# A change to a kernel

A Trainium2 kernel in Tile. Each change is traced through the code before it is run; then its result is given, and at the end why.

## The inputs

From the reference program:

~~~python
D_MODEL = 1024
BATCH = 1
SEQ = 128
DEPTH = 1
DEC_BATCH = 1
DEC_SEQ = 1024
PAST_LEN = 128
GRID_W = 64
HEAD_DIM = 64
N_HEADS_A = 8
N_KV_A = 2
N_HEADS_B = 8
N_KV_B = 2
WIDTH_A = N_HEADS_A * HEAD_DIM
WIDTH_B = N_HEADS_B * HEAD_DIM
MIX_WIDTH = WIDTH_A + WIDTH_B
KV_W_A = N_KV_A * HEAD_DIM
KV_W_B = N_KV_B * HEAD_DIM
SPLIT_SIZES = (WIDTH_A, KV_W_A, KV_W_A, WIDTH_A, WIDTH_B, KV_W_B, KV_W_B, WIDTH_B)
SPLIT_IDX = tuple(int(v) for v in np.cumsum(SPLIT_SIZES)[:-1])
IN_WIDTH = int(sum(SPLIT_SIZES))
Q_BLOCK = 128
WINDOW = 128
ROPE_THETA = 10000.0
EPS = 1e-6
NEG_INF = -1e30
kernel_name = "hybrid_parallel_gqa_window_diffusion_step"
_drawn_inputs = setup_inputs
def setup_inputs(seed: int = 0) -> dict:
    key = jax.random.key(seed)
    ks = jax.random.split(key, 20)
    f32 = jnp.float32
    nrm = lambda k, shape, s: jax.random.normal(k, shape, f32) * s
    return {
        "x_prompt": nrm(ks[0], (BATCH, SEQ, D_MODEL), 1.0),
        "x_sample": nrm(ks[1], (DEC_BATCH, DEC_SEQ, D_MODEL), 1.0),
        "cache_k_a": nrm(ks[2], (DEC_BATCH, DEPTH, PAST_LEN, N_KV_A, HEAD_DIM), 1.0),
        "cache_v_a": nrm(ks[3], (DEC_BATCH, DEPTH, PAST_LEN, N_KV_A, HEAD_DIM), 1.0),
        "cache_k_b": nrm(ks[4], (DEC_BATCH, DEPTH, PAST_LEN, N_KV_B, HEAD_DIM), 1.0),
        "cache_v_b": nrm(ks[5], (DEC_BATCH, DEPTH, PAST_LEN, N_KV_B, HEAD_DIM), 1.0),
        "c": nrm(ks[6], (DEC_BATCH, D_MODEL), 1.0),
        "c_ctx": nrm(ks[7], (D_MODEL,), 1.0),
        "w_mod": nrm(ks[8], (DEPTH, D_MODEL, 3 * D_MODEL), 0.02),
        "b_mod": nrm(ks[9], (DEPTH, 3 * D_MODEL), 0.02),
        "norm_gain": 1.0 + nrm(ks[10], (DEPTH, D_MODEL), 0.02),
        "w_in": nrm(ks[11], (DEPTH, D_MODEL, IN_WIDTH), D_MODEL ** -0.5),
        "qn_a": 1.0 + nrm(ks[12], (DEPTH, HEAD_DIM), 0.02),
        "kn_a": 1.0 + nrm(ks[13], (DEPTH, HEAD_DIM), 0.02),
        "qn_b": 1.0 + nrm(ks[14], (DEPTH, HEAD_DIM), 0.02),
        "kn_b": 1.0 + nrm(ks[15], (DEPTH, HEAD_DIM), 0.02),
        "sink_b": nrm(ks[16], (DEPTH, N_HEADS_B), 0.5),
        "w_out": nrm(ks[17], (DEPTH, MIX_WIDTH, D_MODEL), MIX_WIDTH ** -0.5),
    }
def setup_inputs(seed=0):
    import zlib
    import numpy as np
    out = dict(_drawn_inputs(seed))
    spreads = {}
    factors = {'cache_k_a': 8.0,
     'cache_v_a': 8.0,
     'cache_k_b': 7.668,
     'cache_v_b': 6.31,
     'norm_gain': 3.059,
     'qn_a': 8.0,
     'kn_a': 2.791,
     'qn_b': 8.0,
     'kn_b': 3.039,
     'sink_b': 8.0}
    for name, (base, spread) in spreads.items():
        noise = np.random.default_rng([zlib.crc32(name.encode()), seed]).standard_normal(out[name].shape)
        drawn = base * np.exp(spread * noise) if base else spread * noise
        out[name] = __import__('jax').numpy.asarray(drawn.astype(out[name].dtype))
    for name, factor in factors.items():
        out[name] = (out[name] * factor).astype(out[name].dtype)
    return out
~~~

## The kernel

This version passes the check below. Parts that the changes do not touch are left out, as marked.

~~~python
from contextlib import ExitStack
import numpy as np
import concourse.bass as bass
import concourse.tile as tile
from concourse import mybir
from concourse._compat import with_exitstack
F32 = mybir.dt.float32
F32R = mybir.dt.float32r
BF16 = mybir.dt.bfloat16
AF = mybir.ActivationFunctionType
ALU = mybir.AluOpType
AX = mybir.AxisListType
PSUM = bass.MemoryType.PSUM
DRAM = bass.MemoryType.DRAM
P = 128
D = 1024
KT = D // P
HD = 64
NT = 9
TOK = NT * P
NL = 8
GRID_W = 64
THETA = 10000.0
EPS = 1e-6
NEG = -1e30
CQ = {0: 0, 1: 1280}
CG = {0: 768, 1: 2048}
CKV = {0: 512, 1: 1792}
WRAW = 3
PROMPT_AT = 32
KS = (0, 1, 4, 5, 2, 3, 6, 7)
PL_DVE = (4,)
LAG = 3
LEAD = 4
EARLY = (0, 2)
LOADED = 4
NAT_AT = (0, 1, 2, 3)
NAT_FIRST = (0, 1, 2, 3)
MX_AT = (-4, -3, -2, -2, -1, 4, 5, 5, 7, 7, 8, 8)
MX_FIRST = (0, 1, 2, 2, 3, 4, 4, 5, 6, 6, 7, 8)
PH_DVE = 0
MX_END = 10
SPLIT_LAG = 2
WO_LATE = {12: 8, 13: 9, 11: 21, 14: 22, 15: 23}
WO_STEPS = ((0, 4, 4), (1, 5, 5), (2, 6), (3, 7), (4, 8, 6), (5, 9), (6, 11), (7, 12, 10), (8, 13), (9, 14), (10, 16))
# ... lines 46 to 55 stand in the diff
POOL_LO = ("gb",)
NOG = 5
PES = 3
GATE_LATE = 2
END_AT = (1, 4, 6, 9)
PROMPT_END = (2, 4, 5, 7)
QTS = 5
PROMPT_LEAD = 4
EX_AT = (2, 2, 5)
ROWS_AT = (1, 1, 4, 6)
KV_ORDER = [0] + list(range(1, NT))
GATE_AT = (3, 7)
QUERY_LAST = (0, 1, 2, 4)
CACHE_AT = 8
VC_AT = 6
ONES_AT = 14
KEY_AT = (1, 3, 4)
AHEAD = 3
THIRDS = [(0, 512), (512, 768), (768, TOK)]
GROUP = (1, 2, 4)
def place(t):
    return (t - 1) % NT
def in_order(tc, engines=None):
    last = {}
    for ins in tc.nc.cur_bb.bb.instructions:
        e = ins.engine
        if engines is not None and e not in engines:
            continue
        if e in last:
            tc.add_manual_dep(ins, last[e].name,
                              mybir.DependencyInfo(mybir.DependencyClass.NoSync, mybir.DependencyReason.DATA),
                              reason="in_order")
        last[e] = ins
@with_exitstack
def hybrid_step(ctx, tc, x_prompt, x_sample, cache_k_a, cache_v_a, cache_k_b, cache_v_b,
                cols, w_mod_ss, w_mod_g, b_mod, w_in, qn_a, kn_a, qn_b, kn_b, sink_b, w_out,
                k_ident, k_cos, k_sin, k_mask,
                y_prompt, y_sample, new_k_a, new_v_a, new_k_b, new_v_b):
    nc = tc.nc
    x_tile = [x_prompt[0]] + [x_sample[0, P * i : P * i + P, :] for i in range(NL)]
    y_tile = [y_prompt[0]] + [y_sample[0, P * i : P * i + P, :] for i in range(NL)]
    w_in, w_out = w_in[0], w_out[0]
    dram = ctx.enter_context(tc.tile_pool(name="dram", bufs=1, space=DRAM))
    q_dram = [[dram.tile([P, 1024], F32, name=f"qd{t}_{m}") for m in range(2)] for t in range(NT)]
    g_dram = dram.tile([16 * HD, TOK], F32, name="gd")
    gate_row = dram.tile([2, D], F32, name="gate_row")
    r_dram = [dram.tile([4, P], F32, name=f"rd{i}") for i in range(2 * NL)]
    agenda = {}
    now = [0]
    def later(n, f):
        agenda.setdefault(now[0] + n, []).append(f)
    def tick():
        now[0] += 1
        for f in agenda.pop(now[0], ()):
            f()
    ps = ctx.enter_context(tc.tile_pool(name="ps", bufs=1, space=PSUM))
    BANKS = {"A": 2, "B": 2, "C": 2, "D": 1, "E": 1}
    turn = {"mm": 0, "tr": 0}
    mm_tags = ["BAAB"]
    def bank(tag, name):
        return ps.tile([P, 512], F32, tag=tag, name=name, bufs=BANKS[tag])
    def bank_mm(name):
        turn["mm"] += 1
        return bank(mm_tags[0][turn["mm"] % len(mm_tags[0])], name)
    def bank_tr(name):
        turn["tr"] += 1
        return bank("DE"[turn["tr"] % 2], name)
    cst = ctx.enter_context(tc.tile_pool(name="cst", bufs=1))
    ident_r = cst.tile([P, P], F32R, name="ident_r")
    ident_b = cst.tile([P, P], BF16, name="ident_b")
    few = ctx.enter_context(tc.tile_pool(name="few", bufs=1, side="right"))
    sink = few.tile([P, 8], F32, name="sink")
    nsink = few.tile([P, 8], F32, name="nsink")
    mhalf = few.tile([P, 8], F32, name="mhalf")
    nc.vector.memset(mhalf, -0.5)
    m_nat = [few.tile([P, 4], F32R, name=f"m_nat{i}") for i in range(2)]
    diag = few.tile([4, 4], F32, name="diag")
    few.tile([P, 8], F32, name="pad0")
    def rsqrt_mean(pool, ss, n, width, name):
        ms = pool.tile([P, width], F32, tag="ms", name=f"ms_{name}")
        nc.vector.tensor_scalar(ms, ss, 1.0 / n, EPS, op0=ALU.mult, op1=ALU.add)
        r = pool.tile([P, width], F32, tag="rs", name=f"rs_{name}")
        nc.gpsimd.tensor_tensor(r, ms, mhalf[:, :width], op=ALU.pow)
        return r
    p1 = ExitStack()
    hp = ctx.enter_context(tc.tile_pool(name="hT", bufs=1))
    h_tile = {}
    for i, (a, b) in enumerate(THIRDS):
        for lo in range(2):
            for c in range(0, KT, GROUP[i]):
                h_tile[lo, i, c] = hp.tile([P, GROUP[i], b - a], F32R, tag=f"h{lo}{i}{c}", name=f"h{lo}_{i}_{c}")
    def h_at(lo, i, k, to):
        c = k - k % GROUP[i]
        return h_tile[lo, i, c][:, k - c, to]
    def third(ts):
        for i, (a, b) in enumerate(THIRDS):
            if a <= ts.start and ts.stop <= b:
                return i, slice(ts.start - a, ts.stop - a)
    sm = p1.enter_context(tc.tile_pool(name="sm", bufs=1))
    gain4 = sm.tile([P, 4, HD], F32, name="gain4")
    gsw4 = sm.tile([P, 4, HD], F32, name="gsw4")
    a_mod = sm.tile([P, KT, 2], F32, name="a_mod")
    b_col = sm.tile([P, KT, 2], F32, name="b_col")
    silc = sm.tile([P, 16], F32, name="silc")
    sm.tile([P, 16], F32, name="pad1")
    wrp = p1.enter_context(tc.tile_pool(name="wr", bufs=WRAW))
    wp = p1.enter_context(tc.tile_pool(name="w", bufs=8))
    class Weights:
        def __init__(self, cols, tag):
            self.pools = [(wrp, WRAW)] * KT
            self.cols, self.tag, self.hi, self.lo, self.raw = cols, tag, [], [], []
        def load(self):
            k = len(self.raw)
            if k == KT:
                return
            pool, bufs = self.pools[k]
            raw = pool.tile([P, 512], F32, tag="raw", name=f"raw{self.tag}_{k}", bufs=bufs)
            o = 0
            for c0, n in self.cols:
                nc.sync.dma_start(raw[:, o : o + n], w_in[P * k : P * k + P, c0 : c0 + n])
                o += n
            self.raw.append(raw)
# ... lines 178 to 189 stand in the diff
            self.load()
    W_QA = Weights([(CQ[0], 512)], "qa")
    W_QB = Weights([(CQ[1], 512)], "qb")
    W_GA = Weights([(CG[0], 512)], "ga")
    W_KV = Weights([(CKV[0], 256), (CKV[1], 256)], "kv")
    W_GB = Weights([(CG[1], 512)], "gb")
    def project(out, w, t, k):
        i, tok = third(slice(P * place(t), P * place(t) + P))
        nc.tensor.matmul(out, h_at(0, i, k, tok), w.hi[k], start=(k == 0), stop=False)
        nc.tensor.matmul(out, h_at(0, i, k, tok), w.lo[k], start=False, stop=False)
        nc.tensor.matmul(out, h_at(1, i, k, tok), w.hi[k], start=False, stop=(k == KT - 1))
    def gate_products(out, w, ch, ts, k, first=True, last=True, part=None):
        cs = slice(P * ch, P * ch + P)
        if part != 1:
            gate_high(out, w, cs, ts, k, first)
        if part != 0:
            i, to = third(ts)
            nc.tensor.matmul(out, w.hi[k][:, cs], h_at(1, i, k, to), start=False, stop=(k == KT - 1 and last))
    def gate_high(out, w, cs, ts, k, first):
        i, to = third(ts)
        nc.tensor.matmul(out, w.hi[k][:, cs], h_at(0, i, k, to), start=(k == 0 and first), stop=False)
        nc.tensor.matmul(out, w.lo[k][:, cs], h_at(0, i, k, to), start=False, stop=False)
    beside = [0.0, 0.0, []]
    def block(out, mm, nxt, end):
        for half in range(2):
            tick()
            for k in range(4 * half, 4 * half + 4):
                mm(k)
                if end and k >= SPLIT_LAG:
                    nxt.split()
                beside[0] += beside[1]
                while beside[0] >= 1.0 and beside[2]:
                    beside[0] -= 1.0
                    beside[2].pop(0)()
        if end:
            for k in range(SPLIT_LAG):
                nxt.split()
    sg_tile = []
    def put_gates(pg, m, ch, ts):
        n = ts.stop - ts.start
        sg = sg_tile[-1](f"sg{m}_{ch}_{ts.start}")[:, 0:n]
        nc.scalar.activation(sg, pg, AF.Silu)
        r0 = 512 * m + P * ch
        (nc.scalar, nc.sync)[m].dma_start(g_dram[r0 : r0 + P, ts], sg)
    def put_pair(pg, ch):
        sg = sg_tile[-1](f"sgp{ch}")
        nc.scalar.activation(sg, pg, AF.Silu)
        nc.scalar.dma_start(g_dram[P * ch : P * ch + 2 * P, 512:768].rearrange("(c p) n -> p c n", p=P),
                            sg.rearrange("p (c n) -> p c n", c=2))
    def gates(w, m, nxt, thirds):
        pieces = [(ch, slice(a, b)) for a, b in thirds for ch in range(4)]
        for ch, ts in pieces:
            pg = bank_mm(f"pg{m}_{ch}_{ts.start}")[:, 0 : ts.stop - ts.start]
            block(pg, lambda k: gate_products(pg, w, ch, ts, k), nxt, nxt and (ch, ts) == pieces[-1])
            later(1, lambda pg=pg, ch=ch, ts=ts: put_gates(pg, m, ch, ts))
            yield
    FIRST = [1, 2, 3, 4, 5, 6]
    with tc.tile_pool(name="st", bufs=2, side="right") as st:
        ident = st.tile([P, P], F32, name="ident", bufs=1)
        nc.sync.dma_start(ident, k_ident)
        nc.vector.tensor_copy(ident_r, ident)
        nc.vector.tensor_copy(ident_b, ident)
        nc.gpsimd.tensor_copy(diag, ident[0:4, 0:4])
        colt = st.tile([P, 48], F32, name="colt", bufs=1)
        nc.sync.dma_start(colt, cols)
        st.tile([P, 16], F32, name="pad3", bufs=1)
        def group_sum(out, eye):
            nc.vector.tensor_tensor(out, eye[:, 0:2], eye[:, 32:34], op=ALU.add)
            for a in (64, 96):
                nc.vector.tensor_tensor(out, out, eye[:, a : a + 2], op=ALU.add)
        wm = []
        def load_wm(j):
            w = st.tile([P, KT, 2, P], F32, tag="wm", name=f"wm{j}", bufs=3)
            nc.sync.dma_start(w, w_mod_ss[j])
            wm.append(w)
        nc.scalar.activation(silc, colt[:, 0:16], AF.Silu)
        bsc1 = st.tile([P, 8], F32, name="bsc1", bufs=1)
        st.tile([P, 24], F32, name="pad4", bufs=1)
        nc.vector.tensor_scalar(bsc1, colt[:, 32:40], 1.0, None, op0=ALU.add)
        sil2 = silc.rearrange("p (c k) -> p k c", c=2)
        sil32 = st.tile([P, KT, 32], F32, name="sil32", bufs=1)
        nc.gpsimd.memset(sil32, 0.0)
        nc.vector.tensor_copy(sil32[:, :, 0:2], sil2)
        mrows, pmod = {}, {}
        def modulate_rows(j):
            pm = pmod[j] = bank_tr(f"pm{j}")
            for k in range(KT):
                a = 32 * (k % 4)
                nc.tensor.matmul(pm[a : a + 32, 0:256], sil32[:, k, :], wm[j][:, k].rearrange("p s n -> p (s n)"),
                                 start=(k < 4), stop=(k >= 4), tile_position=(0, a))
            mrows[j] = st.tile([P, 256], F32, tag="mrows", name=f"mrows{j}")
            (nc.scalar.copy if j else nc.vector.tensor_copy)(mrows[j], pm[:, 0:256])
        def modulate(j):
            pm = pmod.pop(j)[:, 256:512]
            for s in range(2):
                cs = slice(P * s, P * s + P)
                nc.tensor.transpose(pm[:, cs], mrows[j][:, cs], ident)
            m4 = st.tile([P, 2, 2], F32, tag="m4", name=f"m4_{j}")
            nc.vector.tensor_reduce(m4, pm.rearrange("p (s g c) -> p s c g", s=2, c=32)[:, :, 0:2, :], axis=AX.X,
                                    op=ALU.add)
# ... lines 290 to 336 stand in the diff
        load_x(5)
        W_GA.load()
        load_x(6)
        load_wm(2)
# ... lines 341 to 386 stand in the diff
            if j < KT:
# ... lines 388 to 420 stand in the diff
                    "p (k a) s n -> p k (a s n)", a=2)
                k0 = 4 * (j - KT + 2)
                c0, n = W_QA.cols[0]
                nc.sync.dma_start(
# ... lines 425 to 432 stand in the diff
            later(4 + i, lambda i=i: put_pair(small[i], 2 * i))
        for _ in gates(W_GA, 0, W_QA, THIRDS[2:]):
            pass
        tick()
        mm_tags[0] = "CAABBC"
        for i, g in enumerate((qn_a, kn_a, qn_b, kn_b)):
            nc.scalar.dma_start(gain4[:, i, :], g.to_broadcast([P, HD]))
        for i in (0, 2):
            nc.vector.tensor_scalar(gain4[:, i, :], gain4[:, i, :], 0.125, None, op0=ALU.mult)
        gv = gain4.rearrange("p a (b s f) -> p (a b) s f", s=2, f=16)
        gw = gsw4.rearrange("p a (b s f) -> p (a b) s f", s=2, f=16)
        nc.vector.tensor_copy(gw[:, :, 0, :], gv[:, :, 1, :])
        nc.vector.tensor_copy(gw[:, :, 1, :], gv[:, :, 0, :])
        nc.scalar.dma_start(sink, sink_b.to_broadcast([P, 8]))
        nc.vector.tensor_scalar(nsink, sink, -1.0, None, op0=ALU.mult)
    def rope_products(pool, qn, nh, tab_c, tab_s, t, name, bufs=2):
        cb = tab_c[:, t - 1, :].unsqueeze(1).to_broadcast([P, nh, HD])
        ra = pool.tile([P, nh, HD], F32, tag="ra", name=f"ra_{name}", bufs=bufs)
        nc.vector.tensor_tensor(ra, qn, cb, op=ALU.mult)
        rb = pool.tile([P, nh, HD], F32, tag="rb", name=f"rb_{name}", bufs=bufs)
        rv = rb.rearrange("p h (b s f) -> p h b s f", s=2, f=16)
        qv = qn.rearrange("p h (b s f) -> p h b s f", s=2, f=16)
        sv = tab_s[:, t - 1, :].rearrange("p (b s f) -> p b s f", s=2, f=16)
        for s in range(2):
            nc.vector.tensor_tensor(rv[:, :, :, s, :], qv[:, :, :, 1 - s, :],
                                    sv[:, :, s, :].unsqueeze(1).to_broadcast([P, nh, 2, 16]), op=ALU.mult)
        return ra, rb
    def rope_tables(pool, which, wait):
        out = []
        for n, src, g in (("tcos", k_cos, gain4), ("tsin", k_sin, gsw4)):
            tab = pool.tile([P, NL, HD], F32, name=f"{n}{which}", bufs=1)
            nc.sync.dma_start(tab, src)
            later(wait, lambda tab=tab, g=g: nc.vector.tensor_tensor(
                tab, tab, g[:, which, :].unsqueeze(1).to_broadcast([P, NL, HD]), op=ALU.mult))
            out.append(tab)
        return out
    with tc.tile_pool(name="qt", bufs=2, side="right") as qt:
        for w in (W_QB, W_KV):
            w.pools = [(qt, KT)] * KT
        sil32 = qt.tile([P, KT, 32], F32, name="sil32g", bufs=1)
        nc.gpsimd.memset(sil32, 0.0)
        nc.vector.tensor_copy(sil32[:, :, 0:2], silc.rearrange("p (c k) -> p k c", c=2))
        sel = qt.tile([P, 2], F32, name="selg", bufs=1)
        group_sum(sel, ident_r.bitcast(F32))
        wg, bg = [], []
        def gate_sum(n, grow):
            pgs = bank_tr(f"pgs{n}")
            nc.tensor.matmul(pgs[0:2], sel, grow, start=True, stop=True)
            nc.vector.tensor_tensor(bg[n], pgs[0:2], bg[n], op=ALU.add)
            nc.sync.dma_start(gate_row[:, 512 * n : 512 * n + 512], bg[n])
        def gate_rows(n):
            pg = bank_mm(f"pgate{n}")
            for k in range(KT):
# ... lines 486 to 489 left out
            later(1, lambda: nc.scalar.copy(grow, pg))
            later(3, lambda: gate_sum(n, grow))
        def load_wg(i):
            n, b = divmod(i, 2)
            wg.append(qt.tile([P, 4, 512], F32, tag="wg", name=f"wg{i}"))
            nc.sync.dma_start(wg[i], w_mod_g[512 * b : 512 * b + 512, 512 * n : 512 * n + 512].rearrange(
                "(k p) n -> p k n", p=P))
        def query(pq, m, t, tabs, n=1):
            nm = f"q{m}_{t}"
            pqv = pq.rearrange("p (h d) -> p h d", d=HD)
            v = {}
            def squares():
                sq = qt.tile([P, 8, HD], F32, tag="sq", name=f"sq{nm}")
                nc.scalar.activation(sq, pqv, AF.Square)
                ss = qt.tile([P, 8], F32, tag="ss", name=f"ss{nm}")
                nc.vector.tensor_reduce(ss, sq, axis=AX.X, op=ALU.add)
                v["r"] = rsqrt_mean(qt, ss, HD, 8, nm)
            def scale():
                qn = qt.tile([P, 8, HD], F32, tag="qn", name=f"qn{nm}")
                nc.vector.tensor_tensor(qn, pqv, v["r"].unsqueeze(2).to_broadcast([P, 8, HD]), op=ALU.mult)
# ... lines 510 to 512 left out
            def rotated():
# ... lines 514 to 516 left out
                if t:
                    nc.vector.tensor_tensor(out, *(pair(a) for a in v["rot"]), op=ALU.add)
                else:
                    nc.vector.tensor_tensor(
                        out, pair(v["qn"]), gain4[:, 2 * m, :].unsqueeze(1).unsqueeze(1).to_broadcast([P, 2, 4, HD]),
                        op=ALU.mult)
                v["qf"] = qf
            def turned():
# ... lines 525 to 529 left out
                nc.scalar.copy(qo[0], ptq)
# ... lines 531 to 539 left out
            for d, f in zip(QUERY_LAST if (m, t) == (1, 0) else QUERY_AT, (squares, scale, rotated, turned)):
                later(n + d, f)
        tabs = {0: rope_tables(qt, 0, 2)}
        for m in range(2):
            w, nxt = ((W_QA, W_QB), (W_QB, W_KV))[m]
            ts = list(range(1, NT)) + [0]
            for t in ts:
                pq = bank_mm(f"pq{m}_{t}")
                if m == 1 and t in (ts[GATE_AT[0]], ts[GATE_AT[1]]):
                    gate_rows(len(wg) // 2 - 1)
                if (m, t) in ((0, ts[-2]), (1, ts[GATE_AT[0]])):
# ... lines 551 to 555 left out
                    bg.append(bgt[32 * n : 32 * n + 2])
                    nc.sync.dma_start(bg[n], b_mod[:, 2 * D + 512 * n : 2 * D + 512 * n + 512].to_broadcast([2, 512]))
# ... lines 558 to 569 left out
        for t in KV_ORDER[:AHEAD]:
            pk = bank_mm(f"pk{t}")
            block(pk, lambda k: project(pk, W_KV, t, k), None, False)
            pks.append(pk)
# ... lines 574 to 584 left out
    POS = [0, 2, 3, 5, 6, 8, 9, 11]
# ... lines 586 to 590 left out
    with tc.tile_pool(name="kt", bufs=2) as kt:
        W_GB.pools[WRAW : WRAW + 2] = [(kt, 2)] * 2
        sg_tile.append(lambda n: kt.tile([P, 512], F32, tag="kh", name=n))
        for b in range(0, 20, 4):
            later(4 + b // 2, lambda b=b: nc.gpsimd.tensor_scalar(
                v_hi[:, 0, b : b + 4, 1, :], gain4, 0.0, 1.0, op0=ALU.mult, op1=ALU.add))
        ones = ident_r.bitcast(F32)[64:68].unsqueeze(1)
        for out, n in ((kla[64:68].rearrange("p g b n -> p (g b) n"), 18), (klp[64:68, 0:2], 2)):
            later(ONES_AT, lambda out=out, n=n: nc.vector.tensor_scalar(
                out, ones.to_broadcast([4, n, P]), 0.0, 1.0, op0=ALU.mult, op1=ALU.add))
        tabs = []
        for n, src in (("kcos", k_cos), ("ksin", k_sin)):
            tabs.append(kt.tile([P, NL, HD], F32, name=n, bufs=1))
            nc.sync.dma_start(tabs[-1], src)
        def put_keys(kf, blk, idx, nm, n):
            v = {}
            def twice():
                k2 = kt.tile([P, 4, 2, HD], F32, tag="kh", name=f"k2{nm}")
                nc.scalar.copy(k2, kf.unsqueeze(2).to_broadcast([P, 4, 2, HD]))
                v["k2"] = k2
            def turned():
# ... lines 612 to 616 left out
                if blk < 0:
                    nc.scalar.copy(khp, p4)
                    low = [(klp[0:64, 0:2], p4[0:64, 0:2], khp[0:64, 0:2]), (klp[:, 2:4], p4[:, 2:4], khp[:, 2:4])]
                else:
                    nc.scalar.copy(kha[:, :, blk, :], p4[:, 0:2])
                    low = [(kla[0:64, :, blk, :], p4[0:64, 0:2], kha[0:64, :, blk, :])]
                    if blk == 0:
                        for g in range(2):
                            four = p4[:, 2 + g].unsqueeze(1).to_broadcast([P, 4, P])
                            nc.scalar.copy(khb[:, g, 1::3, :], four)
                            low.append((klb[:, g, 1::3, :], four, khb[:, g, 1::3, :]))
                    else:
                        at = POS[blk - 1]
                        nc.scalar.copy(khb[:, :, at, :], p4[:, 2:4])
                        low.append((klb[:, :, at, :], p4[:, 2:4], khb[:, :, at, :]))
# ... lines 632 to 634 left out
        def put_values(src, t):
            j = 2 * t if t else 18
            nc.scalar.copy(v_hi[:, :, j : j + 2, 0, :], src)
            later(1, lambda: split_values(src, j))
        def key(pk, t, idx):
# ... lines 640 to 642 left out
            def squares():
                sq = kt.tile([P, 2, 2, HD], F32, tag="sq", name=f"sq{nm}", bufs=1)
                nc.scalar.activation(sq, pkv[:, :, 0], AF.Square)
                ss = kt.tile([P, 4], F32, tag="ss", name=f"ss{nm}")
                nc.vector.tensor_reduce(ss, sq.rearrange("p m g d -> p (m g) d"), axis=AX.X, op=ALU.add)
                v["r"] = rsqrt_mean(kt, ss, HD, 4, nm)
                put_values(pkv[:, :, 1], t)
                if t == 0:
                    vn = kt.tile([P, 4, HD], F32, tag="kf", name="vn").rearrange("p (m g) d -> p m g d", m=2)
                    nc.scalar.copy(vn, pkv[:, :, 1])
                    for m in range(2):
                        nc.sync.dma_start((new_v_a, new_v_b)[m][0, 0], vn[:, m])
            def scale():
                kn = kt.tile([P, 4, HD], F32, tag="kn", name=f"kn{nm}", bufs=1)
                for m in range(2):
                    for g in range(2):
                        i = 2 * m + g
                        nc.vector.scalar_tensor_tensor(kn[:, i], pkv[:, m, 0, g], v["r"][:, i : i + 1],
                                                       gain4[:, 2 * m + 1, :], op0=ALU.mult, op1=ALU.mult)
# ... lines 662 to 664 left out
            def final():
                kf = kt.tile([P, 4, HD], F32, tag="kf", name=f"kf{nm}")
                if t:
                    nc.vector.tensor_tensor(kf, *v["rot"], op=ALU.add)
# ... lines 669 to 674 left out
            for d, f in zip(KEY_AT, (squares, scale, final)):
                later(d, f)
        def tick_now():
            for f in agenda.pop(now[0], ()):
                f()
        put_keys(kc, 0, 0, "c", CACHE_AT)
        later(VC_AT, lambda: nc.scalar.copy(v_hi[:, :, 0:2, 0, :], vc))
        later(VC_AT + 1, lambda: split_values(vc, 0))
        for n, t in enumerate(KV_ORDER):
            if n < AHEAD:
                tick()
                key(pks[n], t, n + 1)
                continue
# ... lines 688 to 693 left out
        later(1, lambda: sg_tile.append(lambda n: wrp.tile([P, 512], F32, tag="raw", name=n)))
        mm_tags[0] = "BC"
        for _ in range(4):
# ... lines 697 to 712 left out
    def max_items(i):
        t, m, g = units[i]
        out = []
        def item(h, b):
# ... lines 717 to 720 left out
            pm = bank("A", f"pmx{i}_{h}_{b}")
            if t == 0:
                for h in range(4):
                    hs = slice(P * h, P * h + P)
# ... lines 725 to 729 left out
        def finish():
# ... lines 731 to 733 left out
            mx = mxtile.pop(i)
# ... lines 735 to 740 left out
            nc.vector.tensor_scalar(mn, m4, -1.0, None, op0=ALU.mult)
            later(TURN, transpose)
        def transpose():
            pt = bank("A", f"ptm{i}")
            nc.tensor.transpose(pt[0:4, 0:P].bitcast(F32R), m_nat[i // 2 % 2], ident_r)
            nc.vector.tensor_tensor(qbtile[i][64:68, :].rearrange("p (h n) -> p h n", h=4),
                                    pt[0:4, 0:P].unsqueeze(1).to_broadcast([4, 4, P]),
                                    diag.unsqueeze(2).to_broadcast([4, 4, P]), op=ALU.mult)
        for h in range(4 if t else 1):
            for b in range(3 if t > 0 else 1):
                out.append(lambda h=h, b=b: item(h, b))
        return out, finish
    def weight_items(i):
        t, m, g = units[i]
        v = {}
        def small(name):
            return qs.tile([P, 4], F32, tag=name, name=f"{name}{i}")
        def first(n):
# ... lines 759 to 763 left out
            for x in ("nm", "sum", "ex", "inv"):
                v[x] = small(x)
        def exp(h, s, scale):
            nc.scalar.activation(penat[i][:, h], s, AF.Exp, bias=v["nm"][:, h : h + 1], scale=scale,
                                 accum_out=v["sum"][:, h : h + 1])
        def item(h):
# ... lines 770 to 774 left out
            s = bank("A", f"sn{i}_{h}")[:, 0:n]
# ... lines 776 to 778 left out
            nc.vector.tensor_tensor_reduce(s, s, mask[:, m0 : m0 + n], -1.0, nsink[:, 4 * g + h : 4 * g + h + 1],
                                           op0=ALU.add, op1=ALU.min, accum_out=v["nm"][:, h : h + 1])
            later(1, lambda: exp(h, s, -1.0))
        def prompt():
            first(P)
            s = bank("A", f"sn{i}")
            for h in range(4):
                hs = slice(P * h, P * h + P)
                nc.tensor.matmul(s[:, hs], qtile[i][:, hs], khp[:, 2 + g, :], start=True, stop=False)
                nc.tensor.matmul(s[:, hs], qtile[i][:, hs], klp[:, 2 + g, :], start=False, stop=True)
            mx = small("mx4")
            nc.vector.tensor_reduce(mx, s.rearrange("p (h n) -> p h n", h=4), axis=AX.X, op=ALU.max)
            nc.vector.scalar_tensor_tensor(v["nm"], mx, -1.0, nsink[:, 4 * g : 4 * g + 4], op0=ALU.mult, op1=ALU.min)
            for h in range(4):
                exp(h, s[:, P * h : P * h + P], 1.0)
        def finish():
            nc.gpsimd.tensor_tensor(v["ex"], v["nm"], sink[:, 4 * g : 4 * g + 4], op=ALU.add)
# ... lines 796 to 805 left out
        def total():
            nc.gpsimd.tensor_tensor(v["sum"], v["sum"], v["ex"], op=ALU.add)
        def divide():
            nc.vector.reciprocal(v["inv"], v["sum"])
            if t == 0:
                for h in range(4):
                    nc.vector.tensor_scalar(penat[i][:, h], penat[i][:, h], v["inv"][:, h : h + 1], None, op0=ALU.mult)
# ... lines 813 to 816 left out
            later(ROWS_AT[3], lambda: nc.gpsimd.tensor_tensor(sgl[i], sgl[i], v["rows"], op=ALU.mult))
        def turned():
            v["pt"] = bank("A", f"pti{i}")[0:4, 0:P]
            nc.tensor.transpose(v["pt"], v["inv"], ident_r.bitcast(F32))
        def put():
            iv = spare[0:4, 512 : 512 + P]
            nc.scalar.copy(iv, v["pt"])
            nc.sync.dma_start(r_dram[i // 2], iv)
        def rows():
            v["rows"] = spare[:, 512:768].rearrange("p (c n) -> p c n", c=2)
            for s in range(2):
                nc.sync.dma_start(v["rows"][HD * s : HD * s + HD],
                                  r_dram[i // 2].rearrange("(c s) n -> s c n", s=2)[s : s + 1].to_broadcast([HD, 2, P]))
# ... lines 830 to 836 left out
    def load_wo(i, pool=None):
        n, k = divmod(i, KT)
# ... lines 839 to 843 left out
    def wo_place(lo, i):
        if i < 8:
            return h_slot(lo, 0, i, f"wo{lo}_{i}")
        if i < 12:
            return h_slot(lo, 1, 2 * (i - 8), f"wo{lo}_{i}")
# ... lines 849 to 852 left out
    def split_wo(i):
        raw = wo_raw.pop(i)
# ... lines 855 to 874 left out
    for i, at, *then in WO_STEPS:
        later(at, lambda i=i, then=then: wo_step(i, *then))
    for n, _ in enumerate(gb):
# ... lines 878 to 886 left out
    qp2.append(ctx.enter_context(tc.tile_pool(name="qp2", bufs=1, side="right")))
# ... lines 888 to 891 left out
    for n in range(2):
        nc.sync.dma_start(gate[n], gate_row[0:1, 512 * n : 512 * n + 512].to_broadcast([P, 512]))
    ogp = ctx.enter_context(tc.tile_pool(name="ogp", bufs=NOG, side="right"))
    w2 = ctx.enter_context(tc.tile_pool(name="w2", bufs=2, side="right"))
    def blocks(t, m, g):
# ... lines 897 to 902 left out
        at = {p: b + 1 for b, p in enumerate(POS)}
        return [(p - p0, v_hi[:, 1, 2 * at.get(p, 0) + g], None) for p in range(p0, p1_)]
    pvb, og = {}, {}
    nsl = [0]
    outq, held = [], [0]
    def load_gate(i):
        if i < NU:
# ... lines 910 to 912 left out
            nc.sync.dma_start(
                sgl[i], g_dram[h0 : h0 + 4 * HD, P * place(t) : P * place(t) + P].rearrange("(c p) n -> p c n", p=P))
    def parts_tiles(i, b):
        return [w3.tile([P, 512], F32R, tag=n, name=f"{n}{i}_{b}") for n in ("ph", "pl")]
    def scores(i, b, blk):
        t, m, g = units[i]
        s = bank("B", f"st{i}_{b}")
        ph, pl = parts_tiles(i, b)
        if m == 1:
# ... lines 922 to 924 left out
            nc.scalar.copy(ph, s)
# ... lines 926 to 930 left out
        pe = w3.tile([P, 512], F32, tag="pe", name=f"pe{i}_{b}", bufs=PES)
# ... lines 932 to 934 left out
        else:
            nc.scalar.copy(ph, pe)
# ... lines 937 to 941 left out
    def values(i, b, last, blk, ph, pl):
        t, m, g = units[i]
        _, vh, vl = blk
        if b == 0:
            pvb[i] = bank("C", f"pv{i}")
# ... lines 947 to 955 left out
        def inverse():
            v["rs"] = w2.tile([64, 512], F32, tag="rs", name=f"rs{i}", bufs=1)
            if m == 1:
                nc.scalar.copy(v["rs"], pv[64:128, :])
                return
            nc.scalar.activation(v["rs"], pv[64:128, :], AF.Ln)
            nc.scalar.activation(v["rs"], v["rs"], AF.Exp, scale=-1.0)
        def gated():
            rs = v["rs"]
# ... lines 965 to 967 left out
            srv = rs.rearrange("p (c s n) -> p c s n", s=2, n=P)
            for s in range(2):
                nc.vector.tensor_tensor(of[64 * s : 64 * s + 64], pvv[:, :, s, :], srv[:, :, s, :],
                                        op=ALU.add if m else ALU.mult)
            nc.gpsimd.tensor_tensor(of, of, sgl.pop(i), op=ALU.mult)
            later(GATE_LATE, lambda: load_gate(i + 2))
            v["of"] = of
        def parts():
            while held[0] == NOG:
                outq.pop(0)()
# ... lines 978 to 980 left out
            nc.scalar.copy(oh, v["of"])
            og[t, 2 * m + g] = oh, ol
            later(1, lambda: nc.gpsimd.tensor_tensor(ol, v["of"], oh, op=ALU.subtract))
# ... lines 984 to 989 left out
    def load_sum(t, n):
        hs = slice(512 * n, 512 * n + 512)
        yt[n] = w2.tile([P, 512], F32, tag="yt", name=f"yt{t}_{n}")
        nc.sync.dma_start(yt[n], x_tile[t][:, hs])
        gt[n] = gate[n]
        if t == 0:
            gt[n] = w3.tile([P, 512], F32, tag="pe", name=f"gt{n}", bufs=PES)
            nc.sync.dma_start(gt[n], gate_row[1:2, hs].to_broadcast([P, 512]))
    def out_items(t, g):
        last = t == units[-1][0]
        def mm(n, k, p):
            if k == KS[0] and p == 0:
                po[n] = bank("DE"[n], f"po{t}_{n}")
# ... lines 1003 to 1007 left out
            nc.tensor.matmul(po[n], a, wo_parts[KT * n + k][lo], start=(k == KS[0] and p == 0),
# ... lines 1009 to 1011 left out
            if k == KS[-1] and p == 2:
                for q in (slice(0, 256), slice(256, 512)) if last and n else (slice(0, 512),):
                    nc.vector.tensor_tensor(po[n][:, q], po[n][:, q], gt[n][:, q], op=ALU.mult)
                    nc.vector.tensor_tensor(yt[n][:, q], po[n][:, q], yt[n][:, q], op=ALU.add)
# ... lines 1016 to 1019 left out
    slots, start = [], []
    for i in range(NU):
        start.append(len(slots))
# ... lines 1023 to 1026 left out
    def put(s, f):
        due.setdefault(s, []).append(f)
    for i, (t, m, g) in enumerate(units):
        if i in EARLY:
            continue
        if m == 0:
            items, done = max_items(i)
            at, end = [start[i - 2] + a for a in (MX_AT if i > 2 else MX_FIRST)], start[i - 2] + MX_END
            if t == 0:
                end = start[i] - LEAD
                at = [end - 1]
        else:
            items, done = weight_items(i)
            at = [start[i - 1] + j for j in (NAT_AT if i > 1 else NAT_FIRST)] if t else [start[i] - PROMPT_LEAD]
            end = at[-1] + 1
        if i >= LOADED:
            first = max(start[i - QTS + 1] - 1, at[0] - LOADLEAD, 0)
            assert first < at[0] or first == 0, (i, first, at)
            put(first, lambda i=i: u_load(i))
        for s, f in zip(at, items):
            put(s, f)
        put(end, done)
    credit, live = 0.0, []
    load_gate(0)
    load_gate(1)
    for s in range(len(slots) + LAG + PROMPT_END[3]):
        tick()
        if s < len(slots):
            live.append((slots[s], slots[s] and scores(slots[s][0], slots[s][1], slots[s][3])))
        for n, at in WO_LATE.items():
            if s == at:
# ... lines 1058 to 1063 left out
        while outq and credit >= 1.0:
            outq.pop(0)()
            credit -= 1.0
        if s >= LAG and live:
            slot, parts = live.pop(0)
# ... lines 1069 to 1094 left out
def _layout(c, c_ctx, norm_gain, b_mod, w_mod):
    cols = np.concatenate([a.reshape(-1, P) for a in (c, c_ctx, norm_gain, b_mod)]).T
    w = w_mod[0].reshape(KT, P, 3, KT, P)
    ss = np.stack([w[:, :, 1], w[:, :, 0]], axis=2).transpose(3, 1, 0, 2, 4)
    return {"cols": cols, "w_mod_ss": ss, "w_mod_g": w_mod[0][:, 2 * D :]}
# ... lines 1100 to 1102 left out
def kernel(**inputs):
# ... lines 1104 to 1113 left out
    for name, a in given.items():
        a = _np.ascontiguousarray(a)
        arrays[f"in_{name}_dram"] = a
        args.append(nc.dram_tensor(f"in_{name}_dram", a.shape, _mybir.dt.from_np(a.dtype), kind="ExternalInput").ap())
    for i, (shape, dtype) in enumerate(_OUTS):
        dt = _mybir.dt.from_np(_np.dtype(dtype))
        args.append(nc.dram_tensor(f"out_{i}_dram", shape, dt, kind="ExternalOutput").ap())
# ... lines 1121 to 1124 left out
~~~

## The check

Each version is built for the chip and then run in the instruction-level simulator with its race detector on. The run must end, and the outputs must be finite and agree with the reference within bounds. A version can fail by a data race, a semaphore race, a deadlock, NaN or inf, wrong values, a read of memory that it has not written, or a refusal by the build. The simulator fills memory that was never written with NaN and refuses most reads of bytes that still belong to an earlier tile. Tile gives a tile its slot at its first write; tiles of one tag take their slots in the order in which the code first writes them, while other ready work may be reordered; a deadlock over slots is found when the kernel is built.

## Change 1, to the kernel above

~~~diff
--- before.py
+++ after.py
@@ -46,10 +46,8 @@
 TURN = 2
 QUERY_AT = (0, 2, 3, 6)
 PAD = 2
-X_FROM = 0
-SECOND_FROM = 4
-WARM = (8, 4, 4, 2)
-WIDE = 5
+SECOND_FROM = 5
+WARM = (8, 4)
 LOADLEAD = 5
 OUTRATE = 2.5
 PADRATE = 3
@@ -178,12 +176,12 @@
         def load_all(self):
             for _ in range(sum(n for _, n in set(self.pools))):
                 self.load()
-        def split(self):
+        def split(self, eng=None):
             k = len(self.hi)
             h = wp.tile([P, 512], F32R, tag="whi", name=f"whi{self.tag}_{k}")
             l = wp.tile([P, 512], F32R, tag="wlo", name=f"wlo{self.tag}_{k}")
             nc.scalar.copy(h, self.raw[k])
-            eng = nc.gpsimd if self.tag in POOL_LO and k % 2 else nc.vector
+            eng = eng or (nc.gpsimd if self.tag in POOL_LO and k % 2 else nc.vector)
             eng.tensor_tensor(l, self.raw[k], h, op=ALU.subtract)
             self.hi.append(h)
             self.lo.append(l)
@@ -290,47 +288,41 @@
             nc.vector.tensor_scalar(a_mod[:, j, :], m4[:, 0], bsc1[:, j : j + 1], colt[:, 16 + j : 17 + j],
                                     op0=ALU.add, op1=ALU.mult)
             nc.vector.tensor_scalar(b_col[:, j, :], m4[:, 1], colt[:, 24 + j : 25 + j], None, op0=ALU.add)
-        xn = {}
+        xn, rx, px = {}, {}, {}
         xT = st.tile([P, KT, TOK], F32, name="xT", bufs=1)
         def load_x(t):
-            xn[t] = st.tile([P, D], F32, tag="xn", name=f"xn{t}", bufs=5)
+            xn[t] = st.tile([P, D], F32, tag="xn", name=f"xn{t}", bufs=4)
             nc.sync.dma_start(xn[t], x_tile[t])
-        for t in FIRST[:4]:
-            load_x(t)
-        rx = {}
-        def scaled(t, r):
-            nc.vector.tensor_scalar(xn[t], xn[t], r, None, op0=ALU.mult)
-        def norm(t, now_=True):
-            xm = xn[t]
+        def squares(t):
             sq = st.tile([P, D], BF16, tag="sq", name=f"sq{t}", bufs=1)
             ss = st.tile([P, 1], F32, tag="ss", name=f"ss{t}")
-            nc.scalar.activation(sq, xm, AF.Square, accum_out=ss)
+            nc.scalar.activation(sq, xn[t], AF.Square, accum_out=ss)
             ms = st.tile([P, 1], F32, tag="ms", name=f"msx{t}")
             nc.gpsimd.tensor_scalar(ms, ss, 1.0 / D, EPS, op0=ALU.mult, op1=ALU.add)
-            r = st.tile([P, 1], F32, tag="rs", name=f"rsx{t}")
-            nc.gpsimd.tensor_tensor(r, ms, mhalf[:, 0:1], op=ALU.pow)
-            if now_:
-                scaled(t, r)
-            else:
-                rx[t] = r
-        def turn_tile(t, tags):
-            at = slice(P * place(t), P * place(t) + P)
+            rx[t] = st.tile([P, 1], F32, tag="rs", name=f"rsx{t}", bufs=4)
+            nc.gpsimd.tensor_tensor(rx[t], ms, mhalf[:, 0:1], op=ALU.pow)
+        def scaled(t):
+            nc.vector.tensor_scalar(xn[t], xn[t], rx.pop(t), None, op0=ALU.mult)
+        def turned_tile(t, tags):
             for c in range(2):
-                px = bank(tags[c], f"px{t}_{c}")
+                px[t, c] = bank(tags[c], f"px{t}_{c}")
                 for i in range(4):
                     k = 4 * c + i
-                    nc.tensor.transpose(px[:, P * i : P * i + P], xn[t][:, P * k : P * k + P], ident)
-                (nc.vector.tensor_copy if c else nc.scalar.copy)(
-                    xT[:, 4 * c : 4 * c + 4, at], px.rearrange("p (k n) -> p k n", n=P))
-        def affine(j, t0, n, cond):
+                    nc.tensor.transpose(px[t, c][:, P * i : P * i + P], xn[t][:, P * k : P * k + P], ident)
+        def keep(t, c, copy):
+            at = slice(P * place(t), P * place(t) + P)
+            copy(xT[:, 4 * c : 4 * c + 4, at], px.pop((t, c)).rearrange("p (k n) -> p k n", n=P))
+        def modulated(j, t0, n, cond):
             w = P * n
             dst = slice(P * place(t0), P * place(t0) + w)
+            i, to = third(dst)
+            a, b = (x[:, j, cond : cond + 1] for x in (a_mod, b_col))
             hf = st.tile([P, 512], F32, tag="hf", name=f"hf{j}_{t0}", bufs=3)
-            nc.vector.tensor_scalar(hf[:, :w], xT[:, j, dst], a_mod[:, j, cond : cond + 1],
-                                    b_col[:, j, cond : cond + 1], op0=ALU.mult, op1=ALU.add)
-            i, to = third(dst)
-            nc.vector.tensor_copy(h_at(0, i, j, to), hf[:, :w])
+            nc.scalar.activation(h_at(0, i, j, to), xT[:, j, dst], AF.Identity, scale=a, bias=b)
+            nc.vector.tensor_scalar(hf[:, :w], xT[:, j, dst], a, b, op0=ALU.mult, op1=ALU.add)
             nc.gpsimd.tensor_tensor(h_at(1, i, j, to), hf[:, :w], h_at(0, i, j, to), op=ALU.subtract)
+        for t in (1, 2, 3, 4):
+            load_x(t)
         load_wm(0)
         W_GA.load()
         load_wm(1)
@@ -341,46 +333,52 @@
         W_GA.load()
         load_x(7)
         load_x(8)
-        small = [bank("C", f"pg0_{ch}_s") for ch in (0, 2)]
+        idle = bank("E", "idle")
         def warm(n):
             for _ in range(n):
-                nc.tensor.matmul(small[0], ident_b, ident_b.unsqueeze(1).to_broadcast([P, 4, P]), start=True, stop=True)
-        rest = [7, 8, 0]
-        second = [x for j in range(KT) for x in ((j, 7, 2, 0), (j, 0, 1, 1))]
+                nc.tensor.matmul(idle, ident_b, ident_b.unsqueeze(1).to_broadcast([P, 4, P]), start=True, stop=True)
+        second = [x for k in range(KT) for x in ((k, 7, 2, 0), (k, 0, 1, 1))]
         def first_gates(ch, k, part=None):
             gate_products(big[ch], W_GA, ch, slice(0, 512), k, part=part)
         def next_gates(ch, k):
             o = 256 * (ch % 2)
             gate_products(small[ch // 2][:, o : o + 256], W_GA, ch, slice(512, 768), k, ch % 2 == 0, ch % 2 == 1)
         def more():
-            ready = [x for x in second if x[0] <= j]
-            if ready and j >= SECOND_FROM:
-                second.remove(ready[0])
-                affine(*ready[0])
-        for j in range(KT + 2):
-            if j == 0:
-                warm(WARM[0])
-                norm(1)
-                norm(2)
-                turn_tile(1, "AB")
-                norm(3)
-                warm(WARM[1])
-                turn_tile(2, "AB")
-                norm(4)
-                turn_tile(3, "DE")
-                modulate_rows(0)
-                turn_tile(4, "AB")
-                modulate(0)
-                affine(0, 1, 4, 0)
-                W_GA.split()
-                load_wm(3)
-                load_x(0)
-                big = [bank("AABB"[ch], f"pg0_{ch}_f") for ch in range(4)]
-                warm(WARM[2])
-                continue
+            if second:
+                modulated(*second.pop(0))
+        copies = nc.scalar.copy, nc.vector.tensor_copy
+        for t in (1, 2, 3, 4):
+            squares(t)
+        warm(WARM[0])
+        for t, tags in ((1, "AB"), (2, "AB"), (3, "CC")):
+            scaled(t)
+            turned_tile(t, tags)
+            if t > 1:
+                for c in range(2):
+                    keep(t - 1, c, copies[c])
+        scaled(4)
+        modulate_rows(0)
+        turned_tile(4, "AB")
+        keep(3, 0, copies[0])
+        keep(4, 0, copies[0])
+        modulate(0)
+        W_GA.split(nc.gpsimd)
+        modulated(0, 1, 4, 0)
+        keep(3, 1, copies[1])
+        keep(4, 1, copies[1])
+        load_wm(3)
+        load_x(0)
+        squares(5)
+        warm(WARM[1])
+        big = [bank("AABB"[ch], f"pg0_{ch}_f") for ch in range(4)]
+        sg_tile.append(lambda n: st.tile([P, 512], F32, tag="sg", name=n))
+        rest = {3: 7, 4: 8, 5: 0}
+        for j in range(1, KT + 2):
             big_on, small_on = j <= KT, 2 <= j
             if j < KT:
                 W_GA.split()
+            if j == KT + 1:
+                put_gates(big[0], 0, 0, slice(0, 512))
             if big_on:
                 first_gates(0, j - 1, 0)
                 first_gates(1, j - 1, 0)
@@ -388,33 +386,40 @@
                 modulate_rows(j)
                 if j + 3 < KT:
                     load_wm(j + 3)
+            if j == 1:
+                scaled(5)
+                squares(6)
+            if j in rest:
+                scaled(rest[j])
+            if j + 1 in rest:
+                squares(rest[j + 1])
             if big_on:
                 first_gates(0, j - 1, 1)
                 first_gates(1, j - 1, 1)
-            if big_on:
                 first_gates(2, j - 1)
             if j < KT:
                 modulate(j)
-                affine(j, 1, 4, 0)
+                modulated(j, 1, 4, 0)
             if big_on:
                 first_gates(3, j - 1)
+            if j == 1:
+                scaled(6)
+                for t, tags in ((5, "DE"), (6, "CC")):
+                    turned_tile(t, tags)
+                    for c in range(2):
+                        keep(t, c, copies[c])
+                small = [bank("C", f"pg0_{ch}_s") for ch in (0, 2)]
+                modulated(0, 5, 2, 0)
+            if j in rest:
+                turned_tile(rest[j], "DE")
+                for c in range(2):
+                    keep(rest[j], c, copies[c])
             if j < KT:
-                if j == 1:
-                    for t in (5, 6):
-                        norm(t)
-                        turn_tile(t, "DE")
-                    affine(0, 5, 2, 0)
-                affine(j, 5, 2, 0)
-            if X_FROM + 1 < j <= X_FROM + 4:
-                t = rest[j - X_FROM - 2]
-                scaled(t, rx.pop(t))
-                turn_tile(t, "DE")
-            if X_FROM < j <= X_FROM + 3:
-                norm(rest[j - X_FROM - 1], False)
+                modulated(j, 5, 2, 0)
             for ch in range(4):
                 if small_on:
                     next_gates(ch, j - 2)
-                if ch % 2 or j >= KT:
+                if j > SECOND_FROM or (j == SECOND_FROM and ch % 2):
                     more()
             if KT - 2 <= j < KT:
                 raw = st.tile([P, KT, 2, P], F32, tag="wm", name=f"raw_qa{j}", bufs=3).rearrange(
@@ -425,8 +430,6 @@
                     raw, w_in[P * k0 : P * k0 + 512, c0 : c0 + n].rearrange("(k p) n -> p k n", p=P))
                 W_QA.raw += [raw[:, k] for k in range(4)]
         assert not second
-        sg_tile.append(lambda n: st.tile([P, 512], F32, tag="hf", name=n, bufs=3))
-        put_gates(big[0], 0, 0, slice(0, 512))
         for ch in range(1, 4):
             later(ch, lambda ch=ch: put_gates(big[ch], 0, ch, slice(0, 512)))
         for i in range(2):
~~~

### Trace

1. The diff, hunk by hunk.
- Constants: `X_FROM` and `WIDE` go, `SECOND_FROM` becomes 5, `WARM` becomes `(8, 4)`.
- `split(self, eng=None)`: the engine of the low-part subtract can be chosen.
- Norm helpers: `norm`/`scaled`/`turn_tile`/`affine` become `squares`/`scaled`/`turned_tile`/`keep`/`modulated`. Tag `xn` goes from 5 to 4 buffers, tag `rs` from 2 to 4. ScalarE now writes the high part of h.
- Prologue: `idle = bank("E", "idle")` takes the warm-up matmuls that used `small[0]` in C. Tile 3 turns through "CC". The j = 0 trip is unrolled. `big` is made after the warm-up. A new tag `sg` of [P, 512] F32 has the pool's 2 buffers.
- Loop: it starts at j = 1, with `rest = {3: 7, 4: 8, 5: 0}`. `small` is made at j = 1 and `put_gates(big[0], ...)` moves to j = 9.
- Tail: the old `sg_tile.append` on tag `hf` and the old `put_gates` call go.

2. Space, since the pools are nearly full. In bytes per partition, `st` holds ident 512, colt 192, pad3 64, wm 24576, bsc1 32, pad4 96, sil32 1024, mrows 2048, m4 64, xT 36864, xn 16384, sq 2048, ss 64, ms 64, rs 128, hf 6144, sg 4096: 94400. The rest is hT 73728, cst 768, sm 2304, wr 6144, w 32768, few about 224: 115936. The total is 210336, against 208 KiB = 212992, the usable figure of the Trainium skill's SBUF page. It fits with about 2500 bytes left. The net growth is 64 bytes: 4096 off xn, 4096 on for sg, 64 for rs.

3. Operands. `nc.scalar.activation(h_at(0, ...), xT[...], AF.Identity, scale=a, bias=b)` takes [P, 1] slices of F32 tiles. The ScalarE page allows per-partition scale and bias operands. VectorE computes `hf` from the same inputs and the low part is `hf` minus the high part, so a small rounding difference between the engines lands in the low part. `W_GA.split(nc.gpsimd)` reads and writes SBUF only, which GpSimd may do. Closed.

4. Does each `modulated` come after its inputs? `more()` runs twice at j = 5 (ch 1 and 3), then four times per trip: 2 + 4 + 4 + 4 + 4 = 18 calls for 16 items. The k values are 0 at j = 5, 1 and 2 at j = 6, 3 and 4 at j = 7, 5 and 6 at j = 8, 7 at j = 9, each with `a_mod` already written. At j = 5 the items need tiles 7, 8 and 0, kept at j = 3, 4 and, earlier in the same trip, 5. `next_gates` at j reads columns 512:768, places 4 and 5, which are tiles 5 and 6. For j - 2 = 0 these come from `modulated(0, 5, 2, 0)` at j = 1. `assert not second` holds.

5. Slots of `xn`, now 4. The first-write order is 1, 2, 3, 4, 5, 6, 7, 8, 0. Tile 5 needs tile 1 turned, tile 8 needs tile 4 turned, and tile 0 needs tile 5 turned at j = 1. On sync, x0 follows raw3 and wm3 and precedes raw4. PE work up to `turned_tile(5)` uses raw0, `wm[0]` and `wm[1]`, and the split at j = 1 uses raw1. All were issued before x0, so no cycle lies there. The four `rs` slots are freed by `scaled(1)`, `scaled(2)` and onward before 5, 6 and 7 need them.

6. Banks A, B and C. Tiles 1, 2 and 4 use A and B, two buffers each. `keep(1, c)` is written before tile 4's transposes; `keep(2, c)` and `keep(4, c)` precede the first write to `big`. Tile 3 takes both C banks, `keep(3, 0)` and `keep(3, 1)` free them, tile 6 takes them at j = 1 and is kept, then `small` takes them. Closed.

7. Banks D and E, one buffer each. `idle` has tag E and is first written in `warm(WARM[0])`. The next tile there is found from `bank_tr`: `turn["tr"]` starts at 0, becomes 1 at its first call, and `"DE"[1 % 2]` is "E". That first call is `pm = pmod[j] = bank_tr(f"pm{j}")` in `modulate_rows(0)`. So pm0 is the second tile of tag E and needs the slot of `idle`.

8. When is `idle` released? A tile's release depends on all its accessors. These are the 8 matmuls of `warm(WARM[0])` and also the 4 of `warm(WARM[1])`, the same closure writing the same `idle`. The second call stands after `modulate_rows(0)`, `turned_tile(4, "AB")`, `modulate(0)` and `squares(5)`. So pm0's first matmul waits for the release of `idle`, and the release waits for four matmuls written later on the same engine.

9. Can those four matmuls run first? Their operands are `ident_b`, ready at once, and `idle`, so data alone would let them be hoisted above `modulate_rows(0)`. The kernel defines `in_order`, which gives every instruction of an engine a NoSync edge from that engine's previous one, with `engines=None` covering all. If it covers TensorE, the edges are: pm0's matmuls before the second warm-up, the second warm-up before the release of `idle`, the release before pm0's matmuls. That is a closed cycle. The call to `in_order` and its engine list are left out, so whether TensorE is covered is not printed.

10. What do the printed lines suggest? Warm-up matmuls placed between real PE work are sure to run there only if PE order is kept, and `block`, `tick` and `later` place PE work slot by slot. The earlier code wrote its warm-ups to `small[0]` in C, whose two tiles were held to the end of the gates and which nobody else asked for meanwhile. Only `modulate_rows`, through `bank_tr`, asks for E while `idle` is still to be written.

11. The rest of D/E, with the cycle set aside: pm1 is in D and read by `modulate(1)` before tile 5 takes "DE". pm2 takes E after `keep(5, 1, ...)`, pm3 takes D, and tile 7 follows `modulate(3)`. No second cycle appears.

12. `put_gates(big[0], ...)` at j = 9 follows the last product into big[0] at j = 8, and `sg_tile` has its entry before that. The delayed `put_gates` and `put_pair` calls use tag `sg`, whose two slots free as the g_dram writes finish. Closed.

13. Weighing: the space, operand, index and `xn` questions close. What remains is the single buffer of tag E: `idle` is held past pm0's first write by a later `warm`, while pm0 needs its slot. With TensorE in program order the build should find this cycle over slots. The one escape is a scheduler free to lift the second warm-up, which rests on an unprinted call. The forecast is a deadlock at build time.

Verdict before the run: it deadlocks (chance of passing: 14 in 100).

### Result

The version deadlocked.

~~~text
DeadlockException: Deadlock detected!
Tile pm0_280 (needed by I-281, InstMatmult from kernel.py::276) is waiting for a slot of tag 'E' of pool 'ps' (bufs=1); all of that tag's slots are held by idle_205.
Tile xn8_203 (needed by I-204, InstDMACopy from kernel.py::295) is waiting for a slot of tag 'xn' of pool 'st' (bufs=4); all of that tag's slots are held by xn4_183, xn5_191, xn6_195, xn7_201.
If the tiles on a line above must be live at the same time, raise bufs= for their tag or give some of them another tag.
  line 1124, in kernel: with _tile.TileContext(nc) as tc:
~~~

## Trying a fix

Step 8 found it: idle_205 holds tag E's one buffer until `warm(WARM[1])`, written after pm0_280. The xn8_203 line follows: xn4_183 frees only after `turned_tile(4, "AB")`, which PE reaches after pm0. Each `warm` call needs its own tile.

~~~diff
--- before.py
+++ after.py
@@ -334,6 +334,6 @@
         load_x(7)
         load_x(8)
-        idle = bank("E", "idle")
         def warm(n):
+            idle = bank("E", f"idle{n}")
             for _ in range(n):
                 nc.tensor.matmul(idle, ident_b, ident_b.unsqueeze(1).to_broadcast([P, 4, P]), start=True, stop=True)
~~~

Tag E now goes idle8, pm0, idle4, px5_1, pm2, and each tile's last accessor is written before the next one's first write. The `bank_tr` turns and the SBUF total stay as they were. With pm0 free, tile 4 can turn and xn8 gets its slot; x0 then waits only for tile 5. The risk is a later slot cycle or a wrong value in the reordered loop, none of which the recount shows. Chance of passing: 86 in 100.

The patched version passed the check.

The run confirms that a tile per `warm` call ends the slot cycle, though the patched version was not run on a chip. The patch cures the fault. It gives up an overlap: the second warm-up waits for the last reader of pm0. "Each `warm` call needs its own tile" is false: one shared tile in D would do, as pm1 comes later. "x0 then waits only for tile 5" holds for its slot; in written order the load also follows wm3.

## Why change 1 failed

The rule is that a slot stays held until the last accessor of its tile, wherever that accessor is written. It comes from Tile's release rule, and the build's message bears it out.

Before the change the warm-ups wrote `small[0]` of tag C. That tag had two buffers, and no other tile asked for them while the warm-ups were still to be written.

On a chip. The build stops while the instructions are being ordered, so no program exists and nothing reaches a chip.

The trace in hindsight. Steps 7 and 8 decided it, and both hold. Steps 9, 10 and 13 rested on an unprinted `in_order` call, and step 10 argued from intent. The result settles the outcome: the build did not lift the second warm-up above pm0. Whether an `in_order` edge or Tile's own ordering kept it there is still not printed.

The trace did not foresee the stalled load of tile 8, which is a consequence. Step 5's finding that `xn` has no cycle of its own fits the patched version, which keeps four `xn` buffers and passes.

To carry over. When a tile moves to a tag whose buffers other tiles also use, list every access to that tile, late closure calls included, and check that none of them waits, through engine order or through data, for a tile that needs the slot it holds.
